# A change to a kernel

A Trainium2 kernel in raw Bass. Each change is traced through the code before it is run; then its result is given, and at the end why.

## The inputs

From the reference program:

~~~python
D_MODEL = 2048
BATCH = 1
SEQ = 256
DEPTH = 1
SSM_WIDTH = D_MODEL // 2
SSM_GROUP = 16
SSM_GROUPS = SSM_WIDTH // SSM_GROUP
SSM_STATE = 64
DT_MIN = 0.001
DT_MAX = 0.1
ATTN_HEADS = 8
HEAD_DIM = 128
ATTN_WIDTH = ATTN_HEADS * HEAD_DIM
MOBA_BLOCK = 256
MOBA_TOPK = 3
Q_BLOCK = 128
REL_BUCKETS = 32
REL_MAX_DIST = 128
D_FF = 4 * D_MODEL
N_MOD = 6
EPS = 1e-6
NEG_INF = -1e30
IN_WIDTH = SSM_WIDTH + 3 * ATTN_WIDTH + 2 * D_MODEL
NSA_WIDTH = D_MODEL // 2
NSA_HEADS = NSA_WIDTH // HEAD_DIM
NSA_KV_HEADS = max(1, NSA_HEADS // 4)
NSA_GROUP = NSA_HEADS // NSA_KV_HEADS
CMP_LEN = 32
CMP_STRIDE = 16
SLC_LEN = 64
N_SELECT = 16
FORCED_SCORE = 1e4
WINDOW = 512
WIN_BLOCK = 128
SLC_Q_CHUNK = 32
RNN_WIDTH = D_MODEL - NSA_WIDTH
RNN_BLOCKS = RNN_WIDTH // HEAD_DIM
RNN_BLOCK_DIM = RNN_WIDTH // RNN_BLOCKS
CONV_WIDTH = 4
LRU_C = 8.0
PEER_HEADS = 8
PEER_KEYS = 128
PEER_EXPERTS = PEER_KEYS * PEER_KEYS
PEER_TOPK = 16
PEER_DQ = 256
PEER_TOK_CHUNK = 128
ROPE_THETA = 10000.0
def setup_inputs(seed=0):
    out = dict(first_inputs(seed))
    for name, value in second_inputs(seed + 1).items():
        if name != "x":
            out[name + "_2"] = value
    return out
def setup_inputs(seed=0):
    import zlib
    import numpy as np
    out = dict(_drawn_inputs(seed))
    spreads = {}
    factors = {'rel_bias': 3.039,
     'norm_mix_g': 8.0,
     'ssm_a_re': 64.0,
     'ssm_a_im': 64.0,
     'ssm_log_dt': 64.0,
     'ssm_b_re': 64.0,
     'ssm_b_im': 64.0,
     'ssm_c_re': 64.0,
     'ssm_c_im': 64.0,
     'b_glu': 8.0,
     'norm_mlp_g': 5.101,
     'norm_mix_g_2': 6.627,
     'norm_ffn_g_2': 28.847,
     'q_norm_g_2': 8.0,
     'k_norm_g_2': 8.0,
     'cmp_pe_k_2': 185.983,
     'cmp_pe_v_2': 90.723,
     'gate_b_2': 6.156,
     'conv_b_2': 5.11,
     'lru_ba_2': 8.0,
     'lru_bi_2': 5.716,
     'out_g_attn_2': 58.659,
     'out_g_rnn_2': 67.644}
    for name, (base, spread) in spreads.items():
        noise = np.random.default_rng([zlib.crc32(name.encode()), seed]).standard_normal(out[name].shape)
        drawn = base * np.exp(spread * noise) if base else spread * noise
        out[name] = jnp.asarray(drawn.astype(out[name].dtype))
    for name, factor in factors.items():
        out[name] = (out[name] * factor).astype(out[name].dtype)
    return out
~~~

## The kernel

This version passes the check below. Parts that the changes do not touch are left out, as marked.

~~~python
from contextlib import ExitStack
import numpy as np
import concourse.bass as bass
from concourse import mybir
F32 = mybir.dt.float32
F32R = mybir.dt.float32r
I32 = mybir.dt.int32
U32 = mybir.dt.uint32
ALU = mybir.AluOpType
ACT = mybir.ActivationFunctionType
AX = mybir.AxisListType
P = 128
T = 256
D = 2048
DC = D // P
EPS = 1e-6
# ... lines 17 to 32 left out
PW = 1024
RAW, HI, AHEAD = 6, 4, 3
PAN = {}
# ... lines 36 to 42 left out
        PAN[name] = at
# ... lines 44 to 48 left out
def _heads():
    at = PAN["qkv"]
    for h in range(8):
# ... lines 52 to 56 left out
        if h == 0:
            first = at
# ... lines 59 to 66 left out
    for first, n in ((0, 16), (34, 8), (32, 1), (66, 2), (33, 1), (68, 16), (58, 8), (42, 16), (16, 16)):
# ... lines 68 to 70 left out
def _choice():
    wq, keys = PAN["wq"], PAN["keys"]
    ORDER[wq + 10:] = [keys, *range(wq + 10, wq + 32), keys, keys + 1]
    PAN["first_keys"], PAN["wq_rest"], PAN["keys"] = wq + 10, wq + 11, wq + 33
_choice()
STREAM = len(ORDER)
for _start in (PAN["u"], PAN["out"], PAN["ff"], PAN["xr"], PAN["out2"], PAN["wq"]):
# ... lines 78 to 83 stand in the diff
    def __init__(self, engine, semaphore):
        self.engine, self.semaphore, self.n = engine, semaphore, 0
    def __call__(self, instruction, wait=True):
# ... lines 87 to 90 left out
    def wait(self):
        self.engine.wait_ge(self.semaphore, self.n)
GRP = {}
FREED = []
def _groups():
    at, count = 0, {"a": 0, "d": 0, "f": 0}
    for name, n, by in (
        ("u", 8, "a"), ("head0", 3, "a"), ("glu", 8, "a"), ("heads", 21, "a"), ("merge", 16, "d"), ("out", 16, "d"),
        ("ff1_0", 16, "f"), ("ff2_0", 16, "d"), ("ff1_1", 16, "f"), ("ff2_1", 16, "d"),
        ("ff1_2", 16, "f"), ("ff2_2", 16, "d"), ("ff1_3", 16, "f"), ("ff2_3", 16, "d"),
        ("in2", 37, "a"), ("out2", 16, "d"), ("wq", 16, "d"),
    ):
        GRP[name] = at
        at += n
        for _ in range(n):
            count[by] += 1
            FREED.append(({"a": "freed_a", "d": "freed_d", "f": "fsum"}[by], count[by]))
_groups()
# ... lines 109 to 115 stand in the diff
IN2_PLACES = (*range(20, 28), 8, 9, 14, 15, *range(8), None, 10, 11, 12, 13, 16, 17, 18, 19, 28, 29, 30, 31)
def in2_bank(n):
    return n % 4 if n < 21 else n % 2
def in2_panel(n):
    for name, first, count in (("xg", 29, 8), ("ksw", 21, 8), ("gl", 20, 1), ("q", 13, 7), ("q0", 12, 1), ("kv", 8, 4)):
# ... lines 121 to 123 left out
BEATS = 48
# ... lines 125 to 128 left out
PICKS = 128
# ... lines 130 to 153 left out
    before = [r for r in range(q) if PLACES[r] == PLACES[q]]
# ... lines 155 to 179 left out
def _consts():
    at = 0
    for name, n in CON_N:
        CON[name] = (at, n)
        at += n
# ... lines 185 to 195 stand in the diff
def constants():
    out = np.zeros((P, CONSTS), np.float32)
# ... lines 198 to 214 left out
    add, mul = np.zeros((P, 2, 16), np.float32), np.zeros((P, 2, 16), np.float32)
# ... lines 216 to 235 left out
def build(nc, a):
    ctx = ExitStack()
    with ctx:
        def sb(name, shape, dt=F32):
            return ctx.enter_context(nc.sbuf_tensor(name, shape, dt))
        x_res = sb("x_res", [P, DC, T])
        cols = sb("cols", [P, COLS])
        con = sb("con", [P, CONSTS])
        ones = sb("ones", [P, P])
        mod = sb("mod", [P, 12 * DC])
        gain = sb("gain", [P, DC])
        rstd = sb("rstd", [P, 2, T])
        csil = sb("csil", [P, 2, DC])
        sg = sb("sg", [P, 4, T])
        mix = sb("mix", [P, 2, T])
        stat = sb("stat", [P, 5, 32])
        sp4 = sb("sp4", [P, 8])
        gate_t = sb("gate_t", [P, 2, 24])
        kcn = sb("kcn", [P, 32])
        kcn2 = sb("kcn2", [P, 32])
        kcr = sb("kcr", [P, 2, 32])
        vcx = sb("vcx", [P, 32])
# ... lines 258 to 263 stand in the diff
        raws = sb("raws", [P, RAW, PW])
        raw = [raws[:, i, :] for i in range(RAW)]
        a_raws = sb("a_raws", [P, HALVES, PW])
# ... lines 267 to 273 left out
        opa_hi, opa_lo = opa_both[:, :, 0, :], opa_both[:, :, 1, :]
        acts = sb("acts", [P, 32, T])
        tmp = acts[:, 16:32, :]
# ... lines 277 to 302 left out
        bias = [sg[:, h, :] if h < 2 else acts[:, 22 + h, :] for h in range(8)]
# ... lines 304 to 313 left out
        acc16 = a_acc[:, :, :].rearrange("p h (c t) -> p (h c) t", t=T)
        raw16 = a_raws[:, :, :].rearrange("p h (c t) -> p (h c) t", t=T)
        u_buf, r_buf = raw16[:, 0:8, :], raw16[:, 8:16, :]
# ... lines 317 to 344 left out
        ps = ctx.enter_context(nc.psum_tensor("ps", [P, 8, 512], F32))
        S = {n: ctx.enter_context(nc.semaphore("s_" + n)) for n in SEMS.split()}
# ... lines 347 to 349 left out
        def col(name, j=0, n=1):
            at = COL[name][0] + j
            return cols[:, at:at + n]
# ... lines 353 to 362 left out
        def modcol(v, n=DC, j=0):
            return mod[:, v * DC + j:v * DC + j + n]
# ... lines 365 to 429 left out
        def _(pe):
            def mm(out, lhs, rhs, start, stop):
                return nc.tensor.matmul(out, lhs, rhs, start=start, stop=stop)
            def panel(p, out, rhs, c0, first, last, ready=None):
# ... lines 434 to 441 stand in the diff
                m.then_inc(S["panel"], 1)
            def wide_panel(p, bank, both, c0, first, last, ready=None):
# ... lines 444 to 451 stand in the diff
                    m = mm(ps[:, bank, :], hi[:, b, :], both[:, c0 + b, :, :].rearrange("p x t -> p (x t)"),
                           first and b == 0, final)
                    if not final:
                        m = mm(ps[:, bank, 0:T], lo[:, b, :], both[:, c0 + b, 0, :], False, False)
                m.then_inc(S["panel"], 1)
            opa, opb = (opa_hi, opa_lo), (opb_hi, opb_lo)
            def linear(p0, g0, rhs, groups=16, ready=None, beat=None, swapped=False, sums=None, between=None,
                       both=None):
                def half(j, x):
                    if both is not None:
                        wide_panel(halves(p0, j, swapped)[x], j % 4, both, 8 * x, x == 0, x == 1,
                                   ready if j == 0 else None)
                        return
                    panel(halves(p0, j, swapped)[x], ps[:, j % 4, 0:T], rhs, 8 * x, x == 0, x == 1,
                          ready if j == 0 else None)
                for j in range(groups):
                    if g0 + j >= 4:
                        wait_freed(pe, g0 + j - 4)
                    half(j, 0)
                    if not (swapped and j < 4):
                        half(j, 1)
                    elif j == 3:
                        for i in range(4):
                            half(i, 1)
                    if between:
# ... lines 477 to 483 stand in the diff
                            sums(k)
# ... lines 485 to 490 stand in the diff
                        return None
                    if k == POOLED:
                        pe.wait_ge(S["part"], n)
                        mm(ps[:, 6, 0:T], ones[:, :], sum_t[:, 0, :], True, False)
                    pe.wait_ge(S["sq"], base + k + 1)
                    return mm(ps[:, 6, 0:T], ones[:, :], tmp[:, k, :], False, k == DC - 1)
                return add
# ... lines 498 to 514 left out
            def ada_sums(g):
                pe.wait_ge(S["adaf"], g + 2)
                pe.wait_ge(S["adacol"], g)
                fold_quarters(0, HALVES, True, True).then_inc(S["adaps"], 1)
# ... lines 519 to 528 left out
            def turn_rows(n, at, qc):
# ... lines 530 to 532 left out
                for kc in range(qc + 1):
                    m = nc.tensor.transpose(ps[:, 6 + n % 2, kc * P:(kc + 1) * P],
# ... lines 535 to 541 stand in the diff
            def direct_steps(q0, q1):
                for q in ON_PE:
# ... lines 544 to 572 left out
                m.then_inc(S["bt"], 1)
            def turn_next(j):
# ... lines 575 to 581 stand in the diff
            def drive(j):
                if j:
# ... lines 584 to 710 left out
            for n in range(1, 16):
                wait_freed(pe, GRP["merge"] + n - 2)
# ... lines 713 to 716 left out
                if n == 3:
                    pe.wait_ge(S["adacol"], 2)
# ... lines 719 to 732 stand in the diff
                panel(in2_panel(n) + x, ps[:, in2_bank(n), 0:T], opa, 8 * x, x == 0, x == 1)
            def group(n):
                part(n, 0)
                part(n, 1)
            def recurrent(r):
                p = PAN[f"lru{r}"]
                pe.wait_ge(S["lo"], p + 1)
# ... lines 740 to 877 left out
            for i in range(12):
                part(31 + i // 2, i % 2)
                if i == 0:
                    pe.wait_ge(S["ptct"], 4)
# ... lines 882 to 902 stand in the diff
                    panel(query_panel(j) + x, ps[:, j % 4, 0:T], opa, 8 * x, x == 0, x == 1)
            def turn_tokens(c):
                for b in range(4):
                    if c:
                        pe.wait_ge(S["hfc"], b + 1)
# ... lines 908 to 911 left out
            def key_scores(p, hps, c, b0):
                for hp in hps:
                    b = hp % 8
                    out = ps[:, b0 + hp // 4, (hp % 4) * P:(hp % 4 + 1) * P]
                    hi, lo = opb_hi[:, hp, c * P:(c + 1) * P], opb_lo[:, hp, c * P:(c + 1) * P]
# ... lines 917 to 959 left out
        def _(act):
# ... lines 961 to 970 left out
            def take(p0, n, dst, swapped=False, between=None):
                for j in range(n):
                    done = halves(p0, j, swapped)[1] + 1
                    split_to(done + AHEAD)
                    act.wait_ge(S["panel"], done)
                    nc.scalar.activation(dst(j), ps[:, j % 4, 0:T], ACT.Copy).then_inc(S["freed_a"], 1)
                    if between:
                        between(j)
            def keep_up(p0, n, swapped=False, square=None):
                for j in range(n):
                    split_to(halves(p0, j, swapped)[1] + 1 + AHEAD)
# ... lines 982 to 987 stand in the diff
                    wait_freed(act, group + k)
                    nc.scalar.activation(tmp[:, k, :], x_res[:, k, :], ACT.Square).then_inc(S["sq"], 1)
                return put
            def square_twice(group):
                def put(k):
                    wait_freed(act, group + k)
                    nc.scalar.activation(tmp[:, k, :], x_res[:, k, :], ACT.Square).then_inc(S["sq"], 1)
                    nc.scalar.activation(acts[:, k, :], x_res[:, k, :], ACT.Square,
                                         scale=col("norm_final_g", k)).then_inc(S["sq"], 1)
# ... lines 997 to 1000 left out
            def first_root():
                act.wait_ge(S["xload"], 16)
                for j in range(4):
                    s = slice(4 * j, 4 * j + 4)
# ... lines 1005 to 1023 stand in the diff
                    nk = P * (u // 2 % 2 + 1)
                    act.wait_ge(S["tp"], UNITS + u + 1)
                    if u >= 2:
                        act.wait_ge(S["pv"], UNITS + u - 1)
                    nc.scalar.activation(pt_buf[:, u % 2, 0:nk], ps[:, 6 + u % 2, 0:nk], ACT.Copy).then_inc(
                        S["ptc"], 1)
                if n < N2:
                    nk = P * (n // 2 % 2 + 1)
                    act.wait_ge(S["sm"], UNITS + n + 1)
                    nc.scalar.activation(p_buf[:, n % 4, 0:nk], p_buf[:, n % 4, 0:nk], ACT.Exp,
                                         bias=stat[:, 0, n:n + 1], scale=-1.0,
                                         accum_out=stat[:, 2, n:n + 1]).then_inc(S["ex"], 1)
            act.wait_ge(S["small"], 32)
            for b, name in enumerate(("c", "c_2")):
                nc.scalar.activation(csil[:, b, :], col(name, 0, DC), ACT.Sigmoid).then_inc(S["sigc"], 1)
            act.wait_ge(S["ang"], 1)
            for k in range(2):
                nc.scalar.activation(par(SI if k == 0 else CO), par(X1 if k == 0 else X2), ACT.Sin).then_inc(
# ... lines 1042 to 1048 stand in the diff
                                     ACT.Copy)
                nc.scalar.activation(ab_t[:, :, j, :], ps[:, 4 + j % 4, 2 * P:4 * P].rearrange("p (r s) -> p r s", r=2),
                                     ACT.Copy).then_inc(S["btc"], 1)
# ... lines 1052 to 1072 left out
            def head_exp(h):
                for qc in range(2):
                    u, nk = 2 * h + qc, P * (qc + 1)
                    act.wait_ge(S["sm"], u + 1)
                    nc.scalar.activation(prob[u % 4][:, 0:nk], prob[u % 4][:, 0:nk], ACT.Exp,
                                         bias=stat[:, 0, u:u + 1], scale=-1.0,
# ... lines 1079 to 1115 left out
            for n in range(16):
                base = PAN["merge"] + 6 * n
                for g in range(2):
                    split_to(base + 2 * g + 2 + AHEAD)
                    act.wait_ge(S["panel"], base + 2 * g + 2)
                    if g == 0:
                        wait_freed(act, GRP["merge"] + n - 2)
# ... lines 1123 to 1125 left out
                    for j in range(3):
                        merged_high(j)
# ... lines 1128 to 1134 stand in the diff
                    done, n = halves(PAN["ff"] + 64 * q, j, q == 0)[1] + 1, 16 * q + j
                    split_to(done + AHEAD)
                    act.wait_ge(S["panel"], done)
                    if n >= 2:
                        act.wait_ge(S["hid"], n - 1)
                    nc.scalar.activation(mix[:, n % 2, :], ps[:, j % 4, T:2 * T], ACT.Copy).then_inc(S["fhalf"], 1)
# ... lines 1141 to 1143 left out
            def square_hidden(n):
                act.wait_ge(S["fsum"], n + 1)
                link(nc.scalar.activation(mix[:, n % 2, :], mix[:, n % 2, :], ACT.Relu))
                link(nc.scalar.activation(mix[:, n % 2, :], mix[:, n % 2, :], ACT.Square))
                nc.scalar.activation(opb_hi[:, n % 16, :], mix[:, n % 2, :], ACT.Copy).then_inc(S["ffc"], 1)
# ... lines 1149 to 1156 stand in the diff
            def take_group(n):
                p = in2_panel(n)
                split_to(p + 2 + AHEAD)
                act.wait_ge(S["panel"], p + 2)
# ... lines 1161 to 1163 left out
            def gate_sigmoids(r, name, buf):
                act.wait_ge(S["panel"], PAN[f"lru{r}"] + 1)
                for k in range(8):
                    A(buf[:, k, :], ps[:, 4 + k // 2, (k % 2) * T:(k % 2 + 1) * T], ACT.Sigmoid,
                      bias=col(name, k)).then_inc(S["lsig"], 1)
# ... lines 1169 to 1230 left out
            for b in range(2):
                act.wait_ge(S["vtt2"], b + 1)
                for v in range(2):
                    ins = A(v_tok2[:, :, 2 * b + v, :], ps[:, 2 + 2 * b, 2 * v * P:2 * (v + 1) * P].rearrange(
# ... lines 1235 to 1244 left out
            for i in range(12):
# ... lines 1246 to 1253 left out
                if i == 10:
                    wait_freed(act, GRP["in2"] + 32)
                    A(acts[:, 28:32, :], acts[:, 28:32, :], ACT.Gelu).then_inc(S["lgel"], 1)
# ... lines 1257 to 1285 stand in the diff
                split_to(done + AHEAD)
                act.wait_ge(S["panel"], done)
                A(opb_hi[:, j, :], ps[:, j % 4, 0:T], ACT.Copy).then_inc(S["hid"], 1)
            def take_tokens(c):
                for b in range(4):
                    act.wait_ge(S["hft"], 4 * c + b + 1)
# ... lines 1292 to 1319 left out
            for c in range(2):
# ... lines 1321 to 1323 left out
                for i, k in enumerate(BY_PE):
# ... lines 1325 to 1328 left out
                    A(mix[:, i % 2, 0:P], ident, ACT.Identity,
                      scale=dots_t[:, c * PICKS + k:c * PICKS + k + 1]).then_inc(S["diag"], 1)
        @block.gpsimd
        def _(pool):
            link = Chain(pool, S["chain_p"])
            def load_a(q):
                if q >= EARLY + HALVES:
# ... lines 1336 to 1341 stand in the diff
            fr = par(FR).unsqueeze(2).broadcast_to([P, 32, 32])
            fi = par(FI).unsqueeze(2).broadcast_to([P, 32, 32])
# ... lines 1344 to 1362 left out
            for f in range(2):
# ... lines 1364 to 1366 left out
                for k in range(4 - f):
# ... lines 1368 to 1370 left out
                    c0, s0, c1, s1 = co[:, :, 0:m], si[:, :, 0:m], co[:, :, m:2 * m], si[:, :, m:2 * m]
# ... lines 1372 to 1403 left out
            def add_square(base, k, both):
# ... lines 1405 to 1408 left out
                for x in range(step):
                    src = tmp if x == 0 else acts
                    ins = TT(sum_t[:, x, :], src[:, 0, :] if k == 1 else sum_t[:, x, :], src[:, k, :], ALU.add)
# ... lines 1412 to 1418 left out
            for beat, base, both in ((0, 4, False), (128, 20, True)):
                for k in range(POOLED):
                    first = 64 * (3 + (beat + k) // BEATS) + beat_ada((beat + k) % BEATS)[0]
                    for q in range(loaded, min(first + HALVES, 64 * ADA_GROUPS)):
                        load_a(q)
                    loaded = max(loaded, min(first + HALVES, 64 * ADA_GROUPS))
                    if k == 1:
                        pool.wait_ge(S["ss"], 1 if beat == 0 else 2)
# ... lines 1427 to 1433 stand in the diff
                c, up, k = n // (2 * PICKS), n // PICKS % 2, n % PICKS
                slot, table, pick = SLOT[n], a["up"] if up else a["down"], c * PICKS + k
                if n in FIRST_OF:
                    pool.wait_ge(S["eix"], 1 + FIRST_OF[n])
                if n == FIRST:
                    pool.wait_ge(S["panel"], STREAM)
# ... lines 1440 to 1445 left out
        def _(dve):
            link = Chain(dve, S["chain_v"])
            V = nc.vector
            TT, TS, STT = V.tensor_tensor, V.tensor_scalar, V.scalar_tensor_tensor
# ... lines 1450 to 1483 left out
            def on_beat(b):
                g, at = 3 + b // BEATS, b % BEATS
                if b == 0:
                    ada_fold(0, HALVES, 64 * g - len(ON_PE))
                if b == 6 or b and at == 0:
                    ada_cols(g - 1)
                first, last = beat_ada(at)
                ada_steps(64 * g + first, 64 * g + last)
                if at == BEATS - 3:
                    ada_fold(0, HALVES, 64 * (g + 1) - len(ON_PE))
# ... lines 1494 to 1498 left out
            def norm_rows(beside):
# ... lines 1500 to 1503 left out
                for j in range(8):
                    beside(j)
                    s = slice(2 * j, 2 * j + 2)
                    TT(tmp[:, s, :], x_res[:, s, :], rstd[:, 1, :].unsqueeze(1).broadcast_to([P, 2, T]),
                       ALU.mult).then_inc(S["nt"], 1)
            def norm_gain(g_name, scale):
# ... lines 1510 to 1539 stand in the diff
                    dve.wait_ge(S["nh"], 8 + j + 1)
                    TT(opa_lo[:, s, :], tmp[:, s, :], opa_hi[:, s, :].bitcast(F32), ALU.subtract).then_inc(S["op"], 1)
            V.memset(mix[32:33, 1, 0:8], NEG).then_inc(S["init"], 1)
            V.memset(stat[:, :, :], 0.0).then_inc(S["init"], 1)
            for b, name in enumerate(("c", "c_2")):
                dve.wait_ge(S["sigc"], b + 1)
# ... lines 1546 to 1607 left out
            rest_to(2)
            ada_cols(0)
# ... lines 1610 to 1616 stand in the diff
                ar, ai_ = (par(i).unsqueeze(2).broadcast_to([P, 32, 32]) for i in (AR, AI))
                if part == 0:
# ... lines 1619 to 1782 left out
            for n in range(16):
# ... lines 1784 to 1798 left out
                for g in range(2):
                    dve.wait_ge(S["panel"], base + 5 + g)
                    dve.wait_ge(S["msig"], 2 * n + g + 1)
                    TT(mix[:, g, :], sg[:, 2 * (n % 2) + g, :], ps[:, 4 * (n % 2) + 2 + g, 0:T], ALU.mult).then_inc(
                        S["mterm"], 1)
# ... lines 1804 to 1823 stand in the diff
                    S["hid"], 1)
            for q in range(4):
                for j in range(16):
# ... lines 1827 to 1829 left out
                    TT(mix[:, n % 2, :], mix[:, n % 2, :], ps[:, j % 4, 0:T], ALU.add).then_inc(S["fsum"], 1)
                    if j:
# ... lines 1832 to 1850 stand in the diff
                    rest_to(PAN["xr"] + k // 4 + AHEAD + 1)
                link(STT(x_res[:, k, :], x_res[:, k, :], col("norm_final_g", k), rstd[:, 1, :], ALU.mult, ALU.mult),
                     wait=False)
            link.wait()
            def conv(half):
# ... lines 1856 to 1867 left out
                ins = TT(opb_lo[:, d_, :], u_buf[:, s_, :], opb_hi[:, d_, :].bitcast(F32), ALU.subtract)
# ... lines 1869 to 2021 left out
            for i in range(12):
# ... lines 2023 to 2040 left out
                elif i < 11:
                    scan(i - 9)
# ... lines 2043 to 2061 stand in the diff
                    ins = STT(y, y, col("out_g_2", k), rstd[:, i // 4, :], ALU.mult, ALU.mult)
                    if k % 2 == 0:
                        link(ins, wait=False)
                    else:
                        link.wait()
                        ins.then_inc(S["yy"], 1)
            def y_low(i):
                dve.wait_ge(S["yhi"], i + 1)
# ... lines 2070 to 2087 stand in the diff
                    y_low(i - 1)
# ... lines 2089 to 2098 stand in the diff
                    for u in range(units):
                        link(V.max(values[:, u, s8_], src[:, u, :]), wait=False)
                    link.wait()
                    for u in range(units):
                        link(V.max_index(indices[:, u, s8_], values[:, u, s8_], src[:, u, :]), wait=False)
# ... lines 2104 to 2248 left out
    q, kc, vc, ks, vs, kw, vw, gl, xr, xg = np.split(
        w2, np.cumsum([1024, 256, 256, 256, 256, 256, 256, 24, 1024]), axis=1)
# ... lines 2251 to 2263 left out
    ada = np.stack([g["w_ada"][0], g["ada_w_2"][0]])
    ada = ada.reshape(2, DC, P, 3, HALVES, PW).transpose(0, 3, 1, 4, 2, 5).reshape(-1, P, PW)
# ... lines 2266 to 2306 left out
~~~

## The check

Each version is built for the chip and then run in the instruction-level simulator with its race detector on. The run must end, and the outputs must be finite and agree with the reference within bounds. A version can fail by a data race, a semaphore race, a deadlock, NaN or inf, wrong values, a read of memory that it has not written, or a refusal by the build. The simulator fills memory that was never written with NaN and refuses most reads of bytes that still belong to an earlier tile.

## Change 1, to the kernel above

~~~diff
--- before.py
+++ after.py
@@ -78,6 +78,8 @@
     ORDER[_start:_start + 8] = [_start + i for i in (0, 2, 4, 6, 1, 3, 5, 7)]
 def query_panel(j):
     return PAN["wq"] + 2 * j if j < 5 else PAN["wq_rest"] + 2 * (j - 5)
+def by(n):
+    return {c: c // n for c in range(0, 16, n)}
 def halves(p0, j, swapped):
     return (p0 + j, p0 + 4 + j) if swapped and j < 4 else (p0 + 2 * j, p0 + 2 * j + 1)
 class Chain:
@@ -109,7 +111,10 @@
 def head_group(h):
     return GRP["head0"] if h == 0 else GRP["heads"] + 3 * (h - 1)
 ADA_GROUPS, HALVES = 6, 4
-POOLED = 13
+POOLED = 15
+FINE = 8
+STARTS = {c: c if c < FINE else FINE + (c - FINE) // 2 for c in (*range(FINE), *range(FINE, 16, 2))}
+PIECES = len(STARTS)
 SC = float(P) ** -0.5
 TWO_PI = (6.28125, 0.0019350051879882812, 3.0199159819e-07)
 SQUARES = (8, 9, 14, 15, 16, 17, 18, 19)
@@ -185,11 +190,11 @@
     return at
 CONSTS = _consts()
 SEMS = """
-small xload rload bload land0 land1 land2 land3 land4 land5 aland0 aland1 aland2 aland3 aland4 aland5 bland0 bland1 bland2 bland3 hi lo panel freed_a freed_d init sigc csl ada adan adaf part
+small xload rload bload land0 land1 land2 land3 land4 land5 aland0 aland1 aland2 aland3 aland4 aland5 bland0 bland1 bland2 bland3 hi lo panel freed_a freed_d init sigc csl ada adan adaf part ypart rsq
 adaps adacol sq ss mean rs nt nh op chain_v chain_p chain_a par ang sin bf ab k0 k0c bt btc cs cx vmm wdone prod
 ymm yadd yg ghi glo gmul msig mterm hid fhalf fsum ffc line_ps line line_out bias vt vtc sc sm ex pn tp ptc pv ov
 uop gn zsq zss zmean zrs zy zsw zrot blkd lsig lsq lgel gsig rnn kcc ksq kss kmean krs kcd vcc vctp vctc
-vtt2 vtc2 gtt gtc csc cmx cex cpn cpt ptct ysq yss ymean yrs yy yhi yop hft hfc scc eix g1 gg used
+vtt2 vtc2 gtt gtc csc cmx cex cpn cpt ptct ysq yss yrs yy yhi yop hft hfc scc eix g1 gg used
 gat0 gat1 gat2 gat3 gat4 gat5 gat6 gat7
 gat8 gat9 gat10 gat11 gat12 gat13 used_p wgt gel diag padd tout xout store
 """
@@ -258,6 +263,7 @@
         cs = sb("cs", [P, 3, 16])
         fold_t = sb("fold_t", [P, P])
         sum_t = sb("sum_t", [P, 2, T])
+        eps_t = sb("eps_t", [P, 2])
         with ExitStack() as over:
             raws_r = over.enter_context(nc.sbuf_tensor("raws_r", [P, RAW, 8, P], F32R))
         w_lo = [raws_r[:, i, :, :] for i in range(RAW)]
@@ -434,8 +440,8 @@
                 hi, lo = w_hi[p % HI], w_lo[p % RAW]
                 pe.wait_ge(S["lo"], p + 1)
                 for b in range(8):
-                    if ready and (c0 + b) % ready[2] == 0:
-                        pe.wait_ge(S[ready[0]], ready[1] + (c0 + b) // ready[2] + 1)
+                    if ready and c0 + b in ready[2]:
+                        pe.wait_ge(S[ready[0]], ready[1] + ready[2][c0 + b] + 1)
                     mm(out, hi[:, b, :], rhs[0][:, c0 + b, :], first and b == 0, False)
                     mm(out, hi[:, b, :], rhs[1][:, c0 + b, :], False, False)
                     m = mm(out, lo[:, b, :], rhs[0][:, c0 + b, :], False, last and b == 7)
@@ -444,8 +450,8 @@
                 hi, lo = w_hi[p % HI], w_lo[p % RAW]
                 pe.wait_ge(S["lo"], p + 1)
                 for b in range(8):
-                    if ready and (c0 + b) % ready[2] == 0:
-                        pe.wait_ge(S[ready[0]], ready[1] + (c0 + b) // ready[2] + 1)
+                    if ready and c0 + b in ready[2]:
+                        pe.wait_ge(S[ready[0]], ready[1] + ready[2][c0 + b] + 1)
                     final = last and b == 7
                     if final:
                         mm(ps[:, bank, 0:T], lo[:, b, :], both[:, c0 + b, 0, :], False, False)
@@ -477,7 +483,7 @@
                         between(j)
                     if beat == 0 and j == 5:
                         ada_sums(2)
-                    if beat is not None and (beat + j) % BEATS == BEATS - 1:
+                    if beat is not None and (beat + j) % BEATS == BEATS - 1 and j < groups - 1:
                         ada_sums(3 + (beat + j) // BEATS)
                     if sums and (j >= 5 if swapped else j >= 2):
                         for k in range(4) if swapped and j == 5 else (j - 2,):
@@ -485,6 +491,8 @@
                 if sums:
                     sums(groups - 2)
                     sums(groups - 1).then_inc(S["ss"], 1)
+                if beat is not None and (beat + groups) % BEATS == 0:
+                    ada_sums(2 + (beat + groups) // BEATS)
             def plain_sums(base, n):
                 def add(k):
                     if k < POOLED:
@@ -535,7 +543,7 @@
                                             p_buf[:, n % 4, kc * P:(kc + 1) * P], ident)
                 m.then_inc(S["tp"], 1)
             pe.wait_ge(S["small"], 32)
-            pe.wait_ge(S["init"], 3)
+            pe.wait_ge(S["init"], 5)
             pe.wait_ge(S["rload"], 16)
             mm(ps[0:8, 5, 0:384], rel_b, con[0:33, CON["bucket"][0]:CON["bucket"][0] + 384], True, True).then_inc(
                 S["line_ps"], 1)
@@ -575,7 +583,7 @@
                 if j >= 4:
                     turn_b(2 * j - 8)
                     turn_b(2 * j - 7)
-            linear(PAN["u"], GRP["u"], opa, 8, ready=("op", 0, 2), swapped=True, between=turn_next)
+            linear(PAN["u"], GRP["u"], opa, 8, ready=("op", 0, by(2)), swapped=True, between=turn_next)
             for g in range(8):
                 wait_freed(pe, GRP["u"] + g)
             pe.wait_ge(S["btc"], 8)
@@ -719,14 +727,14 @@
                 for g in range(2):
                     merge_term(n, g)
             wait_freed(pe, GRP["out"] - 2)
-            linear(PAN["out"], GRP["out"], opa, ready=("op", 16, 4), beat=0, swapped=True, sums=plain_sums(4, 1),
+            linear(PAN["out"], GRP["out"], opa, ready=("op", 16, by(4)), beat=0, swapped=True, sums=plain_sums(4, 1),
                    both=opa_both)
             for q in range(4):
-                linear(PAN["ff"] + 64 * q, GRP[f"ff1_{q}"], opa, ready=("op", 20, 2), beat=16 + 32 * q, swapped=q == 0,
+                linear(PAN["ff"] + 64 * q, GRP[f"ff1_{q}"], opa, ready=("op", 20, STARTS), beat=16 + 32 * q, swapped=q == 0,
                        both=opa_both)
-                linear(PAN["ff"] + 64 * q + 32, GRP[f"ff2_{q}"], opb, ready=("hid", 16 * q, 1),
+                linear(PAN["ff"] + 64 * q + 32, GRP[f"ff2_{q}"], opb, ready=("hid", 16 * q, by(1)),
                        beat=32 + 32 * q, sums=double_sums(20, 2) if q == 3 else None, both=opb_both)
-            linear(PAN["xr"], GRP["in2"], opa, 8, ready=("op", 28, 2), swapped=True)
+            linear(PAN["xr"], GRP["in2"], opa, 8, ready=("op", 20 + PIECES, STARTS), swapped=True)
             def part(n, x):
                 if x == 0:
                     wait_freed(pe, GRP["in2"] + (n - 4 if n < 21 else n - 2))
@@ -882,21 +890,22 @@
                     pe.wait_ge(S["vtc2"], 2)
                 for n in range(3 * i, 3 * i + 3):
                     attend(n)
-            def attended_sums(k):
-                pe.wait_ge(S["ysq"], k + 1)
-                return mm(ps[:, 4, 0:T], ones[:, :], acts[:, SQUARES[k], :], k == 0, k == 7)
             pe.wait_ge(S["sm"], UNITS + 32)
-            for k in range(7):
-                attended_sums(k)
             attend(36)
-            attended_sums(7).then_inc(S["yss"], 1)
-            pe.wait_ge(S["ysq"], 9)
+            pe.wait_ge(S["ypart"], 1)
+            mm(ps[:, 4, 0:T], ones[:, :], sum_t[:, 1, :], True, False)
+            pe.wait_ge(S["ysq"], 8)
+            mm(ps[:, 4, 0:T], ones[:, :], acts[:, SQUARES[7], :], False, True).then_inc(S["yss"], 1)
             for k in range(8):
+                if k == 0:
+                    pe.wait_ge(S["rsq"], 1)
+                if k == 4:
+                    pe.wait_ge(S["ysq"], 9)
                 m = mm(ps[:, 5, 0:T], ones[:, :], r_buf[:, k, :], k == 0, k == 7)
             m.then_inc(S["yss"], 1)
-            linear(PAN["out2"], GRP["out2"], opb, ready=("yop", 0, 2), swapped=True, sums=plain_sums(52, 3),
+            linear(PAN["out2"], GRP["out2"], opb, ready=("yop", 0, by(2)), swapped=True, sums=plain_sums(52, 3),
                    both=opb_both)
-            linear(PAN["wq"], GRP["wq"], opa, groups=4, ready=("op", 36, 2), swapped=True)
+            linear(PAN["wq"], GRP["wq"], opa, groups=4, ready=("op", 20 + 2 * PIECES, STARTS), swapped=True)
             def query(j):
                 wait_freed(pe, GRP["wq"] + j - 4)
                 for x in range(2):
@@ -982,6 +991,7 @@
                     if square and j:
                         square(j - 1)
                 if square:
+                    ready_root()
                     square(n - 1)
             def square_row(group):
                 def put(k):
@@ -1005,19 +1015,33 @@
                     nc.scalar.activation(tmp[:, s, :], x_res[:, s, :], ACT.Square).then_inc(S["sq"], 1)
                 act.wait_ge(S["mean"], 1)
                 inverse_root(rstd[:, 1, :], rstd[:, 0, :]).then_inc(S["rs"], 1)
+            def piece(c0, c1, shift):
+                for k in range(c0, c1):
+                    link(nc.scalar.activation(tmp[:, k, :], tmp[:, k, :], ACT.Identity, bias=shift[:, k:k + 1],
+                                              scale=gain[:, k:k + 1]), wait=False)
+                link.wait()
+                nc.scalar.activation(opa_hi[:, c0:c1, :], tmp[:, c0:c1, :], ACT.Copy).then_inc(S["nh"], 1)
+            def first_operand(shift):
+                act.wait_ge(S["init"], 5)
+                act.wait_ge(S["gn"], 1)
+                for j in range(8):
+                    act.wait_ge(S["nt"], j + 1)
+                    piece(2 * j, 2 * j + 2, shift)
             def operand(n, shift):
                 act.wait_ge(S["gn"], n + 1)
-                for j in range(8):
-                    act.wait_ge(S["nt"], 8 * n + j + 1)
-                    for k in range(2 * j, 2 * j + 2):
-                        link(nc.scalar.activation(tmp[:, k, :], tmp[:, k, :], ACT.Identity, bias=shift[:, k:k + 1],
-                                                  scale=gain[:, k:k + 1]), wait=False)
-                    link.wait()
-                    s = slice(2 * j, 2 * j + 2)
-                    nc.scalar.activation(opa_hi[:, s, :], tmp[:, s, :], ACT.Copy).then_inc(S["nh"], 1)
-            def root(n, out, x):
-                act.wait_ge(S["mean"], n)
-                nc.scalar.activation(out, x, ACT.Sqrt).then_inc(S["rs"], 1)
+                for c, i in STARTS.items():
+                    act.wait_ge(S["nt"], 8 + PIECES * (n - 1) + i + 1)
+                    if c < FINE and c % 2 == 0:
+                        nc.scalar.activation(opa_hi[:, c, :], tmp[:, c, :], ACT.Identity,
+                                             bias=shift[:, c:c + 1]).then_inc(S["nh"], 1)
+                    else:
+                        piece(c, c + (1 if c < FINE else 2), shift)
+            def ready_root():
+                link(nc.scalar.activation(stat[:, 4, 0:1], eps_t[:, 0:1], ACT.Abs_reciprocal_sqrt), wait=False)
+            def row_root(ss):
+                act.wait_ge(S["ss"], ss)
+                nc.scalar.activation(rstd[:, 1, :], ps[:, 6, 0:T], ACT.Abs_reciprocal_sqrt, bias=eps_t[:, 0:1],
+                                     scale=1.0 / D).then_inc(S["rs"], 1)
             def attend(n):
                 if 4 <= n < N2 + 4:
                     u = n - 4
@@ -1042,7 +1066,7 @@
                     S["sin"], 1)
             first_root()
             split_to(PAN["u"] + HI)
-            operand(0, modcol(0))
+            first_operand(modcol(0))
             def copy_turned(j):
                 act.wait_ge(S["bt"], j + 1)
                 nc.scalar.activation(b_t[:, :, j, :], ps[:, 4 + j % 4, 0:2 * P].rearrange("p (r s) -> p r s", r=2),
@@ -1128,7 +1152,7 @@
                 split_to(base + 6 + AHEAD)
             merged_high(3)
             keep_up(PAN["out"], 16, True, square_row(GRP["out"]))
-            root(2, rstd[:, 1, :], rstd[:, 0, :])
+            row_root(2)
             operand(1, modcol(3))
             def hidden(q):
                 for j in range(16):
@@ -1149,8 +1173,10 @@
             for q in range(4):
                 hidden(q)
                 keep_up(PAN["ff"] + 64 * q + 32, 16, False, square_twice(GRP["ff2_3"]) if q == 3 else None)
-            root(3, rstd[:, 1, :], rstd[:, 0, :])
-            root(4, sg[:, 1, :], sg[:, 0, :])
+            act.wait_ge(S["mean"], 2)
+            nc.scalar.activation(sg[:, 1, :], sg[:, 0, :], ACT.Abs_reciprocal_sqrt, bias=eps_t[:, 1:2],
+                                 scale=1.0 / D).then_inc(S["rs"], 1)
+            row_root(3)
             operand(2, modcol(6))
             A = nc.scalar.activation
             take(PAN["xr"], 8, lambda j: acts[:, 20 + j, :], True)
@@ -1257,29 +1283,30 @@
             wait_freed(act, GRP["in2"] + 36)
             A(acc16[:, 0:4, :], acc16[:, 0:4, :], ACT.Gelu).then_inc(S["lgel"], 1)
             square_head(7)
-            link(A(stat[:, 4, 0:1], stat[:, 0, 0:1], ACT.Sqrt, scale=0.0), wait=False)
+            ready_root()
             split_to(PAN["out2"] + AHEAD)
             def y_root(x):
-                act.wait_ge(S["ymean"], x + 1)
-                A(rstd[:, x, :], mix[:, x, :], ACT.Sqrt).then_inc(S["yrs"], 1)
+                act.wait_ge(S["yss"], x + 1)
+                A(rstd[:, x, :], ps[:, 4 + x, 0:T], ACT.Abs_reciprocal_sqrt, bias=eps_t[:, 0:1],
+                  scale=1.0 / 1024).then_inc(S["yrs"], 1)
             def y_high(i):
                 act.wait_ge(S["yy"], i + 1)
                 s = slice(2 * i, 2 * i + 2)
                 A(opb_hi[:, s, :], acts[:, s, :] if i < 4 else u_buf[:, 2 * i - 8:2 * i - 6, :], ACT.Copy).then_inc(
                     S["yhi"], 1)
             y_root(0)
-            act.wait_ge(S["rnn"], 1)
-            A(r_buf, u_buf, ACT.Square).then_inc(S["ysq"], 1)
-            for i in range(2):
+            act.wait_ge(S["rnn"], 2)
+            A(r_buf[:, 4:8, :], u_buf[:, 4:8, :], ACT.Square).then_inc(S["ysq"], 1)
+            for i in range(4):
                 y_high(i)
             y_root(1)
-            for i in range(2, 6):
+            for i in range(4, 6):
                 y_high(i)
             split_to(PAN["out2"] + AHEAD + 1)
             for i in range(6, 8):
                 y_high(i)
             keep_up(PAN["out2"], 16, True, square_row(GRP["out2"]))
-            root(5, rstd[:, 1, :], rstd[:, 0, :])
+            row_root(4)
             operand(3, modcol(9))
             def take_query(j):
                 done = halves(PAN["wq"], j, True)[1] + 1 if j < 4 else query_panel(j) + 2
@@ -1336,6 +1363,8 @@
                     pool.wait_ge(S["ada"], q - HALVES + 1 - len(ON_PE))
                 pool.dma_start(a_raw[q % HALVES], a["ada"][q]).then_inc(bland[q % HALVES], 16)
             nc.gpsimd.memset(ones[:, :], 1.0).then_inc(S["init"], 1)
+            nc.gpsimd.memset(eps_t[:, 0:1], EPS).then_inc(S["init"], 1)
+            nc.gpsimd.memset(eps_t[:, 1:2], EPS * EPS).then_inc(S["init"], 1)
             pool.wait_ge(S["par"], 1)
             TT = nc.gpsimd.tensor_tensor
             pool.wait_ge(S["bload"], 16)
@@ -1427,7 +1456,16 @@
                     add_square(base, k, both)
             for q in range(loaded, 64 * ADA_GROUPS):
                 load_a(q)
-            pool.wait_ge(S["ss"], 3)
+            for k in range(1, 7):
+                pool.wait_ge(S["ysq"], k + 1)
+                first = acts[:, SQUARES[0], :] if k == 1 else sum_t[:, 1, :]
+                ins = TT(sum_t[:, 1, :], first, acts[:, SQUARES[k], :], ALU.add)
+                if k < 6:
+                    link(ins)
+                else:
+                    ins.then_inc(S["ypart"], 1)
+            pool.wait_ge(S["rnn"], 1)
+            TT(r_buf[:, 0:4, :], u_buf[:, 0:4, :], u_buf[:, 0:4, :], ALU.mult).then_inc(S["rsq"], 1)
             for k in range(POOLED):
                 add_square(52, k, False)
             for n in range(4 * PICKS):
@@ -1510,30 +1548,47 @@
                 return STT(gain[:, :], scale, 1.0, col(g_name, 0, DC), ALU.add, ALU.mult)
             def row_root(n, ss):
                 dve.wait_ge(S["ss"], ss)
-                TS(rstd[:, 0, :], ps[:, 6, 0:T], 1.0 / D, EPS, ALU.mult, ALU.add).then_inc(S["mean"], 1)
                 dve.wait_ge(S["rs"], n)
-                link(V.reciprocal(rstd[:, 1, :], rstd[:, 1, :]))
-                refine(rstd[:, 1, :], rstd[:, 0, :])
-            def operand(n, r):
-                def low(j):
-                    low_piece(n, j)
-                for j in range(8):
-                    s = slice(2 * j, 2 * j + 2)
-                    TT(tmp[:, s, :], x_res[:, s, :], r.unsqueeze(1).broadcast_to([P, 2, T]), ALU.mult).then_inc(
-                        S["nt"], 1)
-                    if j >= 2:
-                        low(j - 2)
-                low(6)
-                low(7)
-            def low_piece(n, j):
+                newton(rstd[:, 1, :], ps[:, 6, 0:T], D, EPS, rstd[:, 0, :])
+            def operand(n, r, shift):
+                def low(c, i):
+                    dve.wait_ge(S["nh"], 12 + PIECES * (n - 1) + i + 1)
+                    s = slice(c, c + (1 if c < FINE else 2))
+                    hi = opa_hi[:, s, :].bitcast(F32)
+                    if c < FINE and c % 2 == 0:
+                        m = STT(opa_lo[:, c, :], tmp[:, c, :], shift[:, c:c + 1], opa_hi[:, c, :].bitcast(F32),
+                                ALU.add, ALU.subtract)
+                    else:
+                        m = TT(opa_lo[:, s, :], tmp[:, s, :], hi, ALU.subtract)
+                    m.then_inc(S["op"], 1)
+                dve.wait_ge(S["gn"], n + 1)
+                pieces = list(STARTS.items())
+                for c, i in pieces:
+                    if c < FINE and c % 2 == 0:
+                        m = STT(tmp[:, c, :], x_res[:, c, :], gain[:, c:c + 1], r, ALU.mult, ALU.mult)
+                    elif c < FINE:
+                        m = TT(tmp[:, c, :], x_res[:, c, :], r, ALU.mult)
+                    else:
+                        m = TT(tmp[:, c:c + 2, :], x_res[:, c:c + 2, :], r.unsqueeze(1).broadcast_to([P, 2, T]),
+                               ALU.mult)
+                    m.then_inc(S["nt"], 1)
+                    if i >= 2:
+                        low(*pieces[i - 2])
+                low(*pieces[-2])
+                low(*pieces[-1])
+            def low_piece(j):
                 s = slice(2 * j, 2 * j + 2)
-                dve.wait_ge(S["nh"], 8 * n + (4 if n else 0) + j + 1)
+                dve.wait_ge(S["nh"], j + 1)
                 TT(opa_lo[:, s, :], tmp[:, s, :], opa_hi[:, s, :].bitcast(F32), ALU.subtract).then_inc(S["op"], 1)
             def refine(r, mean):
                 link(TT(mean, mean, r, ALU.mult))
                 link(TT(mean, mean, r, ALU.mult))
                 link(TS(mean, mean, -0.5, 1.5, ALU.mult, ALU.add))
                 link(TT(r, r, mean, ALU.mult))
+            def newton(r, total, n, eps, t):
+                link(STT(t, r, -0.5 / n, r, ALU.mult, ALU.mult))
+                link(STT(t, total, n * eps, t, ALU.add, ALU.mult))
+                link(STT(r, t, 1.5, r, ALU.add, ALU.mult))
             def operand_lo(j0, j1):
                 for j in range(j0, j1):
                     s = slice(4 * j, 4 * j + 4)
@@ -1610,7 +1665,7 @@
             dve.wait_ge(S["adacol"], 1)
             norm_gain("norm_mix_g", modcol(1)).then_inc(S["gn"], 1)
             for j in range(8):
-                low_piece(0, j)
+                low_piece(j)
                 if j % 2:
                     rest_to(3 + j // 2)
             def step_on(out, x, part):
@@ -1804,20 +1859,27 @@
                 dve.wait_ge(S["mterm"], 2 * n + 2)
                 TT(acts[:, 16 + n, :], mix[:, 0, :], mix[:, 1, :], ALU.add).then_inc(S["freed_d"], 1)
             operand_lo(3, 4)
-            def add_gated(p0, gate, beat=None, swapped=False):
+            def add_gated(p0, gate, beat=None, swapped=False, late=None):
                 for j in range(16):
+                    if late and j == 14:
+                        late()
                     done = halves(p0, j, swapped)[1] + 1
                     rest_to(done + AHEAD)
                     dve.wait_ge(S["panel"], done)
                     link(STT(x_res[:, j, :], ps[:, j % 4, 0:T], modcol(gate, 1, j), x_res[:, j, :], ALU.mult, ALU.add))
                     STT(x_res[:, j, :], ps[:, j % 4, T:2 * T], modcol(gate, 1, j), x_res[:, j, :], ALU.mult,
                         ALU.add).then_inc(S["freed_d"], 1)
-                    if beat is not None:
+                    if beat is not None and (beat or j < 15):
                         on_beat(beat + j)
-            add_gated(PAN["out"], 2, 0, True)
-            norm_gain("norm_mlp_g", modcol(4)).then_inc(S["gn"], 1)
+            def next_gain(g_name, scale):
+                return lambda: norm_gain(g_name, scale).then_inc(S["gn"], 1)
+            def final_gain():
+                link(norm_gain("norm_mix_g_2", modcol(7)))
+                TT(gain[:, :], gain[:, :], col("norm_final_g", 0, DC), ALU.mult).then_inc(S["gn"], 1)
+            add_gated(PAN["out"], 2, 0, True, next_gain("norm_mlp_g", modcol(4)))
             row_root(2, 2)
-            operand(1, rstd[:, 1, :])
+            operand(1, rstd[:, 1, :], modcol(3))
+            on_beat(15)
             def hidden_lo(n):
                 dve.wait_ge(S["ffc"], n + 1)
                 TT(opb_lo[:, n % 16, :], mix[:, n % 2, :], opb_hi[:, n % 16, :].bitcast(F32), ALU.subtract).then_inc(
@@ -1832,19 +1894,17 @@
                         hidden_lo(n - 1)
                     on_beat(16 + 32 * q + j)
                 hidden_lo(16 * q + 15)
-                add_gated(PAN["ff"] + 64 * q + 32, 5, 32 + 32 * q)
-            link(norm_gain("norm_mix_g_2", modcol(7)))
-            TT(gain[:, :], gain[:, :], col("norm_final_g", 0, DC), ALU.mult).then_inc(S["gn"], 1)
-            row_root(3, 3)
-            mean3, root3 = sg[:, 0, :], sg[:, 1, :]
-            link(TT(mean3, rstd[:, 1, :], rstd[:, 1, :], ALU.mult))
-            link(STT(mean3, ps[:, 5, 0:T], 1.0 / D, mean3, ALU.mult, ALU.mult))
-            TS(mean3, mean3, EPS, None, ALU.add).then_inc(S["mean"], 1)
+                add_gated(PAN["ff"] + 64 * q + 32, 5, 32 + 32 * q, False, final_gain if q == 3 else None)
+            total3, root3 = sg[:, 0, :], sg[:, 1, :]
+            dve.wait_ge(S["ss"], 3)
+            link(TS(total3, ps[:, 5, 0:T], 1.0, None, ALU.mult))
+            STT(total3, ps[:, 6, 0:T], EPS, total3, ALU.mult, ALU.add).then_inc(S["mean"], 1)
+            dve.wait_ge(S["mean"], 2)
+            dve.wait_ge(S["rs"], 3)
+            newton(root3, total3, D, EPS * EPS, sg[:, 2, :])
+            operand(2, root3, modcol(6))
             dve.wait_ge(S["rs"], 4)
-            link(V.reciprocal(root3, root3))
-            refine(root3, mean3)
-            link(TT(root3, root3, rstd[:, 1, :], ALU.mult))
-            operand(2, root3)
+            newton(rstd[:, 1, :], ps[:, 6, 0:T], D, EPS, rstd[:, 0, :])
             ada_cols(5)
             for k in range(DC):
                 if k % 4 == 0:
@@ -2043,19 +2103,14 @@
                 else:
                     link.wait()
                     dve.wait_ge(S["lgel"], 1)
-                    link(TT(u_buf[:, 0:4, :], u_buf[:, 0:4, :], acts[:, 28:32, :], ALU.mult), wait=False)
+                    TT(u_buf[:, 0:4, :], u_buf[:, 0:4, :], acts[:, 28:32, :], ALU.mult).then_inc(S["rnn"], 1)
             take_out(15)
             dve.wait_ge(S["lgel"], 2)
-            link(TT(u_buf[:, 4:8, :], u_buf[:, 4:8, :], acc16[:, 0:4, :], ALU.mult))
-            link.wait()
-            V.tensor_copy(stat[:, 4, 1:2], stat[:, 0, 0:1]).then_inc(S["rnn"], 1)
-            def y_mean(x):
+            TT(u_buf[:, 4:8, :], u_buf[:, 4:8, :], acc16[:, 0:4, :], ALU.mult).then_inc(S["rnn"], 1)
+            def y_root(x):
                 dve.wait_ge(S["yss"], x + 1)
-                TS(mix[:, x, :], ps[:, 4 + x, 0:T], 1.0 / 1024, EPS, ALU.mult, ALU.add).then_inc(S["ymean"], 1)
-            def y_root(x):
                 dve.wait_ge(S["yrs"], x + 1)
-                link(V.reciprocal(rstd[:, x, :], rstd[:, x, :]))
-                refine(rstd[:, x, :], mix[:, x, :])
+                newton(rstd[:, x, :], ps[:, 4 + x, 0:T], 1024, EPS, mix[:, x, :])
             def y_scale(i):
                 for k in range(2 * i, 2 * i + 2):
                     y = acts[:, k, :] if k < 8 else u_buf[:, k - 8, :]
@@ -2070,18 +2125,17 @@
                 s = slice(2 * i, 2 * i + 2)
                 TT(opb_lo[:, s, :], acts[:, s, :] if i < 4 else u_buf[:, 2 * i - 8:2 * i - 6, :],
                    opb_hi[:, s, :].bitcast(F32), ALU.subtract).then_inc(S["yop"], 1)
-            y_mean(0)
             y_root(0)
             y_scale(0)
             y_scale(1)
             y_low(0)
-            y_mean(1)
             y_scale(2)
             y_low(1)
             y_scale(3)
             y_low(2)
+            y_low(3)
             y_root(1)
-            y_low(3)
+            dve.wait_ge(S["rnn"], 2)
             for i in range(4, 8):
                 y_scale(i)
                 if i > 4:
@@ -2089,10 +2143,9 @@
                 if i == 6:
                     rest_to(PAN["out2"] + AHEAD + 1)
             y_low(7)
-            add_gated(PAN["out2"], 8, None, True)
-            norm_gain("norm_ffn_g_2", modcol(10)).then_inc(S["gn"], 1)
+            add_gated(PAN["out2"], 8, None, True, next_gain("norm_ffn_g_2", modcol(10)))
             row_root(5, 4)
-            operand(3, rstd[:, 1, :])
+            operand(3, rstd[:, 1, :], modcol(9))
             def best16(units, src, values, indices):
                 for r in range(2):
                     s8_ = slice(8 * r, 8 * r + 8)
~~~

### Trace

1. Hunks in order.
 - `by(n)`; `POOLED` 13→15; `FINE`, `STARTS`, `PIECES`; semaphores `ypart`, `rsq` added, `ymean` removed; tile `eps_t`.
 - PE: `ready[2]` becomes a dict; last `ada_sums` moves behind `sums`; `init` 3→5; new `ready` tuples; attention square sum on bank 4 from `sum_t[:, 1, :]`; `r_buf` sum on bank 5.
 - ACT: `ready_root`, `row_root`, `piece`, `first_operand`, new `operand`, `y_root` from PSUM, `r_buf[4:8]` square.
 - Pool: `eps_t` memsets, attention sum, `r_buf[0:4]` square, `ss` wait removed.
 - DVE: `newton`, pieced `operand`, `late` gains, delayed `on_beat(15)`, `rnn` counted twice, reordered y part.

2. Piece counts. `STARTS` maps 0..7 to 0..7 and 8, 10, 12, 14 to 8..11, so `PIECES` = 12. `nt`: 8 from `norm_rows`, then 9..20, 21..32, 33..44; ACT waits `8 + PIECES * (n - 1) + i + 1`, giving 9, 21, 33. `nh`: the old formula gives 8n+4+j+1, so 12 precede operand 1; the new one gives 13, 25, 37. `op`: out ends at 20, and the bases are 20, 32, 44. In a panel with c0=0 every b waits; with c0=8 the keys are 8, 10, 12, 14. The last piece waits 20+11+1 = 32. All agree.

3. Does the lag in DVE `operand` close a cycle? At i=2 it waits for `nh` of piece 0, and ACT needs only `nt` of piece 0. The tail takes pieces 10 and 11. Even fine pieces: tmp = x·gain·r, ACT writes hi = tmp+shift, DVE writes (tmp+shift)−hi. Odd ones go through `piece`, which applies gain and shift in place and copies to `opa_hi` behind `link.wait()`. Each takes gain exactly once.

4. `gain` is rewritten at j=14. Its earlier ACT readers ended before the preceding operand's `nh` counts, which DVE has waited for. `modcol(4)` comes with group 2, copied at beat 6; `modcol(7)` with group 3, at beat 48; `modcol(10)` with `ada_cols(5)`. DVE's own read of gain follows `dve.wait_ge(S["gn"], n + 1)`.

5. Roots. `rs`: first 1, `row_root(2)` 2, sg root 3, `row_root(3)` 4, `row_root(4)` 5; DVE waits 2, 3, 4, 5. `mean` is 1, then 2. The `ss` values 2, 3, 4 match. Algebra: the product of both roots is rsqrt((S2+EPS·S1)/D + EPS²); `total3` holds S2+EPS·S1 and the bias is `eps_t[:, 1:2]`. `newton` forms r(1.5 − 0.5 r²(total/n+eps)), with a link between steps, and its STT takes one PSUM input. Legal and right.

6. Bank conflict on bank 6 or 5? In the ff2_3 tail DVE reads 5 and 6 before `mean` 2; ACT reads 6 after it; DVE reads 6 again after `rs` 4. These are ordered. May PE write 6 before the late `newton(rstd[:, 1, :], ps[:, 6, 0:T], ...)`? PE can start xr once `op` arrives. Its panels need `lo`, and DVE had run `rest_to(done + AHEAD)`, three panels into xr; further ones come from `rest_to(PAN["xr"] + k // 4 + AHEAD + 1)`, after the newton. The first xr groups write banks 0..3. Closed.

7. Moved `ada_sums`: beat 32 with 16 groups gives 48, so g = 3; beat 80 gives 96, g = 4; beat 128 gives 144, g = 5. The old indexes were 3, 4, 5. For g=5, `adaf` 7 is raised at beat 141 (j=13), before PE needs it. Its output bank is not printed.

8. `on_beat(15)` delayed behind `operand(1)`: does Pool stall? At k=14 Pool loads up to first(14)+4, needing `ada` through beat 13, done before j=14. Its add needs `sq` of tile 14, which follows `freed_d` of j=14. Beat 15's loads come from this Pool loop too, without depending on later DVE work. With `POOLED` = 15, PE starts the sum at k=15 with `part`, then adds tile 15; the final call returns a matmul. For base 20, beats 142 and 143 follow the same pattern. The body of `double_sums` and the `part` increment are left out.

9. `sum_t` without the `ss` 3 wait. Pool's first write follows `ysq` 2, raised by ACT after ACT passed `ss` 3, so the double sums are read. Pool adds squares 0..6 with k=1..6, linked, then `ypart`; PE takes that sum with start and square 7 with stop after `ysq` 8. Eight squares, each once. `sum_t[:, 0, :]` has the same cover. PE writes bank 4 after `sm` UNITS+32 as before; it may now overlap `take_out(15)`, whose bank is left out. The old code had the bank-4 group open across that PV matmul, so an output there would have conflicted.

10. `r_buf`. DVE does `link.wait()` at i=11, so the scans are complete; Pool then squares `u_buf[0:4]` into `r_buf[0:4]` after `rnn` 1. ACT squares the other half after `rnn` 2. PE waits `rsq` at k=0 and `ysq` 9 at k=4. Does DVE scale `u_buf` under Pool's read? `y_scale(4)` follows `y_root(1)`, which needs `yss` 2, after `rsq`. DVE's own read-after-write is covered by its `rnn` 2 wait.

11. Cycle in the y part? DVE has issued both `rnn` increments before `y_root(0)`. ACT does `y_root(0)`, the square, `y_high` 0..3; DVE gives `yy` 1..4 and takes `yhi` 1..4 before `y_root(1)`. ACT's `y_root(1)` needs `yss` 2, whose inputs are already made. DVE lows go 0..3, then 4..7 in order. No cycle. ACT reads bank 4+x before DVE, by `yrs`.

12. `eps_t`: two Pool memsets raise `init`; five increments in all (three Pool, two DVE). ACT waits 5 before any use. `ready_root` writes `stat[:, 4, 0:1]`, a dummy cell already so used at out2. Semaphores grow by one and SBUF by a few bytes. GpSimd operands are all SBUF. `Abs_reciprocal_sqrt` is not described by the Trainium skill; one Newton step follows each use whose value matters.

13. Forecast: no printed line gives a fault. The riskiest new access is the late DVE read of bank 6 after operand 2, closed by PE's dependence on `lo` from the later `rest_to`; next is Pool's write of `sum_t`, closed through `ysq` and ACT's `ss` wait. Residual doubt lies in left-out waits on `init` or `rnn` and in the new activation function. A pass is expected.

Verdict before the run: it passes the check (chance of passing: 80 in 100).

### Result

The version passed the check.

## Why change 1 passed

A near version failed with a data race:

~~~text
PsumBankConflict: PSUM bank conflict (core 0): Activation READ(ps) and the earlier DVE READ(ps) both use PSUM bank 6, partitions 0-31, and nothing orders them: the earlier instruction is DVE instruction #908 and engine Activation is only synchronized with DVE instructions through #907.
[cut]
~~~

From that version to this one (the hunks that bear on the fault; 4 others are left out):

~~~diff
--- before.py
+++ after.py
@@ -1174,7 +1174,8 @@
                 hidden(q)
                 keep_up(PAN["ff"] + 64 * q + 32, 16, False, square_twice(GRP["ff2_3"]) if q == 3 else None)
+            act.wait_ge(S["mean"], 2)
+            nc.scalar.activation(sg[:, 1, :], sg[:, 0, :], ACT.Abs_reciprocal_sqrt, bias=eps_t[:, 1:2],
+                                 scale=1.0 / D).then_inc(S["rs"], 1)
             row_root(3)
-            act.wait_ge(S["mean"], 2)
-            nc.scalar.activation(sg[:, 1, :], sg[:, 0, :], ACT.Abs_reciprocal_sqrt, scale=1.0 / D).then_inc(S["rs"], 1)
             operand(2, modcol(6))
             A = nc.scalar.activation
@@ -1547,7 +1549,6 @@
             def row_root(n, ss):
                 dve.wait_ge(S["ss"], ss)
-                link(TS(rstd[:, 0, :], ps[:, 6, 0:T], 1.0 / D, EPS, ALU.mult, ALU.add))
                 dve.wait_ge(S["rs"], n)
-                newton(rstd[:, 1, :], rstd[:, 0, :], sg[:, 2, :])
+                newton(rstd[:, 1, :], ps[:, 6, 0:T], D, EPS, rstd[:, 0, :])
             def operand(n, r, shift):
                 def low(c, i):
@@ -1585,7 +1586,7 @@
                 link(TS(mean, mean, -0.5, 1.5, ALU.mult, ALU.add))
                 link(TT(r, r, mean, ALU.mult))
-            def newton(r, mean, t, scale=1.0):
-                link(STT(t, r, -0.5 * scale, r, ALU.mult, ALU.mult))
-                link(TT(t, t, mean, ALU.mult))
+            def newton(r, total, n, eps, t):
+                link(STT(t, r, -0.5 / n, r, ALU.mult, ALU.mult))
+                link(STT(t, total, n * eps, t, ALU.add, ALU.mult))
                 link(STT(r, t, 1.5, r, ALU.add, ALU.mult))
             def operand_lo(j0, j1):
@@ -1895,13 +1896,14 @@
                 hidden_lo(16 * q + 15)
                 add_gated(PAN["ff"] + 64 * q + 32, 5, 32 + 32 * q, False, final_gain if q == 3 else None)
-            mean3, root3 = sg[:, 0, :], sg[:, 1, :]
+            total3, root3 = sg[:, 0, :], sg[:, 1, :]
             dve.wait_ge(S["ss"], 3)
-            link(TS(rstd[:, 0, :], ps[:, 6, 0:T], 1.0 / D, EPS, ALU.mult, ALU.add))
-            STT(mean3, rstd[:, 0, :], D * EPS, ps[:, 5, 0:T], ALU.mult, ALU.add).then_inc(S["mean"], 1)
+            link(TS(total3, ps[:, 5, 0:T], 1.0, None, ALU.mult))
+            STT(total3, ps[:, 6, 0:T], EPS, total3, ALU.mult, ALU.add).then_inc(S["mean"], 1)
             dve.wait_ge(S["mean"], 2)
+            dve.wait_ge(S["rs"], 3)
+            newton(root3, total3, D, EPS * EPS, sg[:, 2, :])
+            operand(2, root3, modcol(6))
             dve.wait_ge(S["rs"], 4)
-            newton(root3, mean3, sg[:, 2, :], 1.0 / D)
-            operand(2, root3, modcol(6))
-            newton(rstd[:, 1, :], rstd[:, 0, :], sg[:, 2, :])
+            newton(rstd[:, 1, :], ps[:, 6, 0:T], D, EPS, rstd[:, 0, :])
             ada_cols(5)
             for k in range(DC):
@@ -2108,7 +2110,6 @@
             def y_root(x):
                 dve.wait_ge(S["yss"], x + 1)
-                link(TS(mix[:, x, :], ps[:, 4 + x, 0:T], 1.0 / 1024, EPS, ALU.mult, ALU.add))
                 dve.wait_ge(S["yrs"], x + 1)
-                newton(rstd[:, x, :], mix[:, x, :], sg[:, 2, :])
+                newton(rstd[:, x, :], ps[:, 4 + x, 0:T], 1024, EPS, mix[:, x, :])
             def y_scale(i):
                 for k in range(2 * i, 2 * i + 2):
~~~

The easiest place to break is the root: ACT now reads the sum in PSUM itself, with `nc.scalar.activation(rstd[:, 1, :], ps[:, 6, 0:T], ...)`, while DVE reads the same bank for `newton`. The PSUM page counts two engines' reads of one bank and quadrant as a collision, and the message applies the same rule.

In the near version DVE's `row_root` read `ps[:, 6, 0:T]` with a TS right after its `ss` wait, and ACT's `row_root` read it after the same `ss`. Nothing ordered the two. The tail after the `add_gated` call of q = 3 had this shape as well: ACT's `row_root(3)` came before its `mean` 2 wait. The message gives bank 6 but not the site; the first, `row_root(2, 2)`, is likely. `y_root` repeated the pattern on banks 4 and 5.

Here DVE's `row_root` reads PSUM only inside `newton`, behind `dve.wait_ge(S["rs"], n)`, which ACT's read raises. In the tail DVE reads banks 5 and 6 before raising `mean` 2, ACT waits for `mean` 2 before `row_root(3)`, and DVE reads bank 6 again after `rs` 4. In `y_root` the `yrs` wait comes first. Before change 1 only DVE read these sums; ACT took its input from `rstd`, `sg` or `mix` in SBUF. The simulator pass does not settle chip behaviour.

The trace in hindsight. The forecast was right. Step 6 ordered the tail's bank 6 reads by `mean` 2 and `rs` 4; the near version lacked the `mean` 2 wait before ACT's read there. Step 11 did the same for banks 4 and 5 through `yrs`. For `row_root(2)` and `row_root(4)`, step 5 listed the `rs` waits but never posed the read-against-read conflict, and step 13 ranked PE's later write as the main risk. Step 7 left the unprinted output bank of `ada_sums` open; step 9 inferred the bank of `take_out(15)`; step 8 left the body of `double_sums` open. The pass shows that the check found no fault in these, nor in `Abs_reciprocal_sqrt` followed by one Newton step.

To carry over. When a change lets a second engine read a PSUM bank directly, check that every pair of reads of one quadrant of that bank by the two engines is ordered, since a shared wait on the producer orders neither against the other.
